# A change to a kernel

A Trainium2 kernel in raw Bass. Each change is traced through the code before it is run; then its result is given, and at the end why.

## The inputs

From the reference program:

~~~python
D_MODEL = 1024
BATCH = 1
SEQ = 128
DEPTH = 1
DEC_BATCH = 1
DEC_SEQ = 512
PAST_LEN = 128
GRID_W = 64
N_BRANCH = 4
BRANCH_WIDTH = D_MODEL // 4
FT_GROUPS = 4
FT_GROUP = BRANCH_WIDTH // FT_GROUPS
RW_HEAD = 64
RW_HEADS = BRANCH_WIDTH // RW_HEAD
RW_LORA_W = 32
RW_LORA_A = 32
RW_LORA_G = 64
RW_GN_EPS = 64e-5
GLA_HEADS = 4
GLA_DV = BRANCH_WIDTH // GLA_HEADS
GLA_DK = GLA_DV // 2
GLA_KEY_WIDTH = GLA_HEADS * GLA_DK
GLA_RANK = 16
GLA_TAU = 16.0
GLA_CHUNK = 64
CONV_W = 3
N_EXPERTS = 64
EXPERT_FF = 256
SHARED_FF = 256
TOP_K = 8
N_GROUPS = 8
TOPK_GROUPS = 4
ROUTED_SCALE = 2.5
MOE_BLOCK = 128
NORM_EPS = 1e-6
IN_SIZES = (BRANCH_WIDTH,
            BRANCH_WIDTH, BRANCH_WIDTH, BRANCH_WIDTH,
            2 * RW_LORA_W, 2 * RW_LORA_A, RW_LORA_G,
            GLA_KEY_WIDTH, GLA_KEY_WIDTH, BRANCH_WIDTH,
            2 * GLA_RANK, BRANCH_WIDTH,
            BRANCH_WIDTH, BRANCH_WIDTH, BRANCH_WIDTH,
            N_BRANCH * D_MODEL)
~~~

The reference program's inputs, by name, type and shape:

~~~text
x_prompt: float32 [1, 128, 1024]
x_sample: float32 [1, 512, 1024]
state_rwkv: float32 [1, 1, 2, 4, 64, 64]
state_gla: float32 [1, 1, 2, 4, 32, 64]
c: float32 [1, 1024]
c_ctx: float32 [1024]
w_mod: float32 [1, 1024, 6144]
b_mod: float32 [1, 6144]
g_norm_mix: float32 [1, 1024]
g_norm_ffn: float32 [1, 1024]
w_in: float32 [1, 1024, 6880]
rw_w0: float32 [1, 2, 256]
rw_w_up: float32 [1, 2, 32, 256]
rw_a0: float32 [1, 2, 256]
rw_a_up: float32 [1, 2, 32, 256]
rw_g_up: float32 [1, 64, 256]
rw_k_k: float32 [1, 256]
rw_k_a: float32 [1, 256]
rw_r_k: float32 [1, 4, 64]
rw_ln_w: float32 [1, 256]
rw_ln_b: float32 [1, 256]
gla_a_up: float32 [1, 2, 16, 128]
gla_a_b: float32 [1, 2, 128]
gla_norm: float32 [1, 256]
conv_w: float32 [1, 3, 256]
w_branch: float32 [1, 4, 256, 1024]
w_out: float32 [1, 1024, 1024]
w_router: float32 [1, 1024, 64]
b_router: float32 [1, 64]
we_gate: float32 [1, 64, 1024, 256]
we_up: float32 [1, 64, 1024, 256]
we_down: float32 [1, 64, 256, 1024]
ws_gate: float32 [1, 1024, 256]
ws_up: float32 [1, 1024, 256]
ws_down: float32 [1, 256, 1024]
g_final: float32 [1024]
~~~

## The kernel

This version passes the check below. Parts that the changes do not touch are left out, as marked.

~~~python
from contextlib import ExitStack
import numpy as np
import concourse.bass as bass
from concourse import mybir
F32, U32, I32 = mybir.dt.float32, mybir.dt.uint32, mybir.dt.int32
ALU = mybir.AluOpType
ACT = mybir.ActivationFunctionType
AX = mybir.AxisListType
P = 128
D = 1024
KD = D // P
T_LAT, T_CTX = 512, 128
T = T_LAT + T_CTX
NT = T // P
# ... lines 15 to 19 left out
N_MIX = 22
# ... lines 21 to 36 left out
    def link(self, ins):
        ins.then_inc(self.sem, 1)
        self.k += 1
        self.eng.wait_ge(self.sem, self.base + self.k)
# ... lines 41 to 83 left out
def norm_and_project(nc, m):
# ... lines 85 to 87 left out
    with Tools(nc, "norm_and_project") as a:
# ... lines 89 to 91 left out
        part = a.sb("mod_part", [P, 2, D])
# ... lines 93 to 116 left out
        with nc.Block() as block:
# ... lines 118 to 165 left out
            def _(act):
                act.wait_ge(cond_in, 16)
                act.wait_ge(c_ready, 1)
                act.activation(c_act[:, :, 0:2], c_raw[:], ACT.Sigmoid).then_inc(c_ready, 1)
# ... lines 170 to 179 left out
            def _(dve):
# ... lines 181 to 205 left out
                for i, r in enumerate(FIRST):
                    for h in range(2):
                        dve.wait_ge(mod_mm, 2 * i + h + 1)
                        dve.tensor_copy(part[:, i, h * 512:(h + 1) * 512], ps_mod[:, h, :]).then_inc(copied, 1)
# ... lines 210 to 223 left out
                for j, (r, h) in enumerate(halves):
# ... lines 225 to 228 left out
                    dve.tensor_copy(part[:, j % 2, 0:512], ps_mod[:, j % 2, :]).then_inc(copied, 1)
# ... lines 230 to 235 left out
            def _(pe):
# ... lines 237 to 246 left out
                def columns(i):
# ... lines 248 to 250 left out
                    for k in range(KD):
                        mm = pe.matmul(ps_cols[:, FIRST[i], k, :], part[:, i, k::KD], sel[:], start=True, stop=True)
                    mm.then_inc(cols_mm, 1)
                def summed(j):
# ... lines 255 to 257 left out
                    pe.matmul(ps_sum[:], sel[:], part[:, j % 2, 0:512], start=True, stop=True).then_inc(sum_mm, 1)
# ... lines 259 to 293 left out
def fourier_and_conv(nc, m):
    with Tools(nc, "fourier_and_conv") as a:
# ... lines 296 to 298 left out
        mixed = a.sb("ch_mixed", [P, NT, 2, 2 * P])
# ... lines 300 to 305 left out
        with nc.Block() as block:
# ... lines 307 to 312 left out
            def _(pe):
# ... lines 314 to 322 left out
                for c in range(2):
                    for t in range(CTX):
                        for part in range(2):
                            mm = pe.matmul(ps_lat[:, c, :], mixed[:, t, c, part * P:(part + 1) * P],
                                           lat_dft[:, t, part, :], start=(t + part == 0),
                                           stop=(t == CTX - 1 and part == 1))
                    mm.then_inc(tok_mm, 1)
                for c in range(2):
                    for part in range(2):
                        mm = pe.matmul(ps_ctx[:, c * P:(c + 1) * P], mixed[:, CTX, c, part * P:(part + 1) * P],
                                       ctx_dft[:, part, :], start=(part == 0), stop=(part == 1))
                mm.then_inc(tok_mm, 1)
            @block.scalar
            def _(act):
                for n in range(2 * NT):
                    act.wait_ge(ch_mm, n + 1)
                    act.activation(mixed[:, n // 2, n % 2, :], ps_ch[:, n % 2, 0:2 * P], ACT.Copy).then_inc(ch_out, 1)
# ... lines 340 to 367 left out
def project_and_prepare(nc, m, r):
    C0 = -float(np.exp(-0.5))
    KK_AT, ZW, ZA, GATE_AT, BONUS_AT = (10, 0), ((10, 1), (12, 1)), ((11, 0), (13, 0)), (17, 0), (17, 1)
    with Tools(nc, "rwkv_prepare") as a:
# ... lines 372 to 387 left out
        with nc.Block() as block:
# ... lines 389 to 404 left out
            def _(act):
# ... lines 406 to 408 left out
                def decays(d):
# ... lines 410 to 412 left out
                    for c in range(2):
                        s = act.activation(sg[:, c, :], z[:, c, 0:T], ACT.Sigmoid,
                                           bias=m.vec[:, W0 + 2 * d + c:W0 + 2 * d + c + 1])
                    s.then_inc(sg_ok, 1)
                def rates(d):
                    act.wait_ge(za_mm, d + 1)
                    for c in range(2):
                        s = act.activation(ag[:, c, :], z[:, c, 0:T], ACT.Sigmoid,
# ... lines 421 to 431 left out
                act.activation(pr[0:64, GDGA, :], pr[0:64, GDGA, :], ACT.Sigmoid).then_inc(squashed, 1)
# ... lines 433 to 555 left out
def rwkv_scan(nc, m, r):
# ... lines 557 to 563 left out
    with Tools(nc, "rwkv_scan") as a:
# ... lines 565 to 587 left out
        both = lambda d, b, k: ps[d][:, b, :].rearrange("p (n k t) -> p n k t", n=4, k=2)[:, :, k, :]
# ... lines 589 to 593 left out
        with nc.Block() as block:
# ... lines 595 to 634 left out
            def _(pe):
# ... lines 636 to 686 left out
                def turn(k):
                    src, dst, lo, hi = turns[k]
                    d, b = banks_of_turn[k % 4]
                    if k >= 4:
                        pe.wait_ge(turned_out, k - 3)
                    for q in range(lo, hi):
                        for c in range(2):
                            for par in range(2):
                                at = (q - lo) * 2 * C + c * C
                                mm = pe.matmul(ps[d][rows(par), b, at:at + C], src[rows(par), c, q * C:(q + 1) * C],
                                               ident(par), start=True, stop=True)
                    mm.then_inc(turned, 1)
# ... lines 699 to 763 left out
                for s in range(NT + 1):
# ... lines 765 to 774 left out
                    for li in range(1, NL + 1):
# ... lines 776 to 792 left out
                        if s == 0:
                            for k in range(3 * li - 3, 3 * li):
                                turn(k)
# ... lines 796 to 871 left out
            def _(dve):
# ... lines 873 to 899 left out
                def grow_state(n, d):
# ... lines 901 to 915 left out
                    elif n + 1 < 2 * NT:
# ... lines 917 to 963 left out
def gla_and_merge(nc, m):
# ... lines 965 to 978 left out
    with Tools(nc, "gla_and_merge") as a:
        two = lambda n, shape: [a.sb(f"{n}{d}", shape) for d in range(2)]
        w, hT, pr = m.merge_ring, m.hT_back, m.proj
        gate, part = a.sb("merge_gate", [P, 2, T]), a.sb("merge_part", [P, 2, T])
# ... lines 983 to 992 left out
        S = [late[:, 4 * T + d * BW:4 * T + (d + 1) * BW] for d in range(2)]
# ... lines 994 to 1020 left out
        with nc.Block() as block:
            @block.sync
            def _(sp):
# ... lines 1024 to 1035 left out
                for f in range(2, NF):
# ... lines 1037 to 1052 left out
                    if f == DENSE + 6:
                        sp.wait_ge(c_ready, 1)
                        sp.wait_ge(b_ready, 1)
                        sp.dma_start(m.w_out_sb, m.w_out[0].rearrange("(k p) n -> p k n", p=P)).then_inc(ahead, 16)
# ... lines 1057 to 1062 left out
            def _(pool):
# ... lines 1064 to 1076 left out
                def add(f):
# ... lines 1078 to 1080 left out
                    to = m.merged[:, TILES[f][1], :]
                    pool.tensor_add(to, to, part[:, f % 2, :]).then_inc(added, 1)
# ... lines 1083 to 1191 left out
            def _(act):
                ch = Chain(act, act_chain)
                def sigmoid(f):
# ... lines 1195 to 1197 left out
                    act.activation(gate[:, f % 2, :], logit(buf(f))[:, 0:T], ACT.Sigmoid).then_inc(gated, 1)
# ... lines 1199 to 1235 left out
                for j in range(ROUND_AT, 2 * NF):
# ... lines 1237 to 1241 left out
                    if j == TURN_AT:
                        turned(kdtok[:].rearrange("p d t n -> p (d t n)"), kd_mm, kd_out)
                        act.activation(sg, pr[:, GG:GG + 2, :], ACT.Sigmoid).then_inc(o_gate, 1)
# ... lines 1245 to 1254 left out
            def _(dve):
                ch = Chain(dve, dve_chain)
                mask = m.const[:, GBLK * P:(GBLK + 2) * P]
                def multiply(f):
# ... lines 1259 to 1262 left out
                    to = m.merged[:, i, :] if f < KD else part[:, f % 2, :]
# ... lines 1264 to 1359 left out
                for j in range(ROUND_AT, 2 * NF):
# ... lines 1361 to 1397 left out
                    if j == 2 * NF - 1:
                        dve.wait_ge(added, NF - 1 - KD)
                        dve.wait_ge(multiplied, NF)
                        to = m.merged[:, TILES[NF - 1][1], :]
                        ch.link(dve.tensor_add(to, to, part[:, (NF - 1) % 2, :]))
N_EXP, N_GRP, TOP_K, TOP_G, FF = 64, 8, 8, 4, 256
# ... lines 1404 to 1432 left out
def place_experts(m):
    gu, dn = m.slots[:, 0:SLOTS * GU], m.slots[:, SLOTS * GU:]
    m.w_gu = gu.rearrange("p (s j c k n) -> p s j c k n", s=SLOTS, j=2, c=2, k=KD // 2)
    m.w_dn = dn.rearrange("p (s k n) -> p s k n", s=SLOTS, k=2)
    free = flat(m.w_out_sb)
    part = lambda at, n: free[:, at:at + n]
    pairs = lambda ap: ap.rearrange("p (b f) -> p b f", b=2)
    m.exp_y, m.exp_xg = pairs(part(0, 2 * D)), pairs(part(2 * D, 2 * D))
    m.exp_xT = part(4 * D, 2 * D).rearrange("p (b k t) -> p b k t", b=2, k=KD)
    m.exp_sg, m.exp_hs, m.exp_hsT = (pairs(part(6 * D + 2 * FF * n, 2 * FF)) for n in range(3))
    m.wide = part(6 * D + 6 * FF, 4 * P).rearrange("p (j e) -> p j e", e=N_EXP)
    beyond = flat(m.proj[:])[:, KD * D + NT * D:]
    m.idx_all = beyond[:, 0:4 * IDX_BLOCKS].bitcast(U32).rearrange("p (r g) -> p r g", g=4)
    m.pos8 = beyond[:, 4 * IDX_BLOCKS:4 * IDX_BLOCKS + NT * TOP_K].rearrange("p (t j) -> p t j", t=NT)
    extra = m.extra[:]
    levels = m.const[:, LEV_F * P:ONES * P]
    m.score = levels[:, 0:NT * N_EXP].rearrange("p (t e) -> p t e", t=NT)
    m.wsum = levels[:, NT * N_EXP:NT * N_EXP + 1]
    m.product = extra[:, 0:TOP_K * N_EXP].rearrange("p (j e) -> p j e", e=N_EXP)
    m.iota_e, m.first_cap = extra[:, 512:512 + N_EXP], extra[:, 576:576 + 2 * N_EXP].rearrange("p (c e) -> p c e", c=2)
    m.idx_e = extra[:, 704:704 + NT * TOP_K].rearrange("p (t j) -> p t j", t=NT)
    m.shared_sg, m.shared_hs, m.shared_hsT = part(0, FF), pairs(part(FF, 2 * FF)), pairs(part(3 * FF, 2 * FF))
    m.list_f = part(5 * FF, 4 * P).rearrange("p (g q j) -> p g q j", g=4, q=4)
    m.list_u = part(5 * FF + 4 * P, P).bitcast(U32)
def output_and_route(nc, m):
    with Tools(nc, "output_and_route") as a:
        w_out = m.w_out_sb
        room = Room(m.slots[:, 0:3 * GU], m.slots[:, SLOTS * GU:SLOTS * GU + 3 * DN])
        w_r = room.take([P, KD, N_EXP])
        mod = room.take([P, 2, 3, D])
        sq = room.take([P, D])
        h2, h2_quarters = room.take([P, 2, D]), room.take([P, 2, D])
        h2T = [m.merged[:, :, t * P:(t + 1) * P] for t in range(NT)]
        ss, rms = room.take([P, NT]), room.take([P, NT])
        sg, hs, hsT = m.shared_sg, m.shared_hs, m.shared_hsT
        bias = room.take([P, N_EXP])
        rc = room.take([P, C_LAST])
        score = m.score
        sel, selm, chosen = room.take([P, N_EXP]), room.take([P, N_EXP]), room.take([P, NT, N_EXP])
        top, gs, g8, gm, pen = (room.take(s) for n, s in (("top", [P, N_GRP, 8]), ("gs", [P, 8]), ("g8", [P, 8]),
                                                       ("gm", [P, 8]), ("pen", [P, 8])))
        idx_u, idx_g, eq_g = room.take([P, 8], U32), room.take([P, 8]), room.take([P, TOP_G, N_GRP])
        e8, idx_e = room.take([P, 8]), m.idx_e
        eq = room.take([P, NT, TOP_K, N_EXP])
        wide = room.take([P, TOP_K, N_EXP])
        pos_in, pos8, addr = room.take([P, N_EXP]), m.pos8, room.take([P, NT, 8])
        addr_u, tok_u = room.take([P, NT, 8], U32), room.take([P, NT], U32)
        no_token = room.take([P, N_EXP * T // P], U32)
        cnt, key, tmp, hit = (room.take([P, N_EXP]) for n in ("cnt", "key", "tmpe", "hit"))
        cnt_p, key_p, rank_p = (room.take([P, 1]) for n in range(3))
        moved, by_rank = room.take([P, 2, N_EXP]), room.take([P, 2, N_EXP])
        over, above = room.take([P, 4, N_EXP]), room.take([P, 4, QUADS])
        limits, even, half = room.take([P, 1]), room.take([P, QUADS // 2]), room.take([P, 1])
        large, rounds, blocks, ends = (room.take([P, QUADS]), room.take([P, QUADS]), room.take([P, QUADS]),
                                       room.take([P, 3, QUADS]))
        past, past_end, quad, start, inside, large3 = (room.take([P, 3, QUADS]), room.take([P, 3, QUADS]), *(
            room.take([P, 3]) for n in range(4)))
        turns, turn, strip, edge, edges = (room.take([P, 2, 3]), room.take([P, 2]), room.take([P, 2, 4]), room.take([P, 2, 3]),
                                           room.take([P, 2, 4, 3]))
        size, size_turn, slot = room.take([P, 2, 3]), room.take([P, 2, 3]), room.take([P, 3, 4])
        rank, found = room.take([P, 3, 4]), room.take([P, 3, 4])
        at_rank = flat(eq)[:, 0:12 * N_EXP].rearrange("p (r e) -> p r e", r=12)
        before_round, done4, scal = room.take([P, 1]), room.take([P, 4]), room.take([P, len(COUNTS)])
        begin, first, of_expert, diag2 = (room.take([P, QUADS]), room.take([P, 4, QUADS]), room.take([P, 2]),
                                          room.take([P, 2, N_EXP]))
        list_row8 = room.take([P, 2, 4])
# ... lines 1499 to 1504 stand in the diff
            "w_in", "r_in", "mix_mm", "mix_out", "sq_ok", "ms_ok", "rms_ok", "h2_ok", "h2_store", "turned", "h2T_ok", "r_mm",
            "r_out", "gu_mm", "sig_ok", "hs_ok", "hs_turned", "hsT_ok", "y_mm", "y_out", "m_ok", "pos_mm", "pos_ok",
            "zeroed", "list_zero", "addr_ok", "scattered", "cnt_mm", "tab_ok", "tab_store", "tab_in", "chain",
            "quarters_ok", "move_ok", "move_mm", "row_ok", "row_mm")))
        list_rows, list_in = a.sems("e_list_rows", "e_list_in")
        iota_e, iota_p = rc[:, C_IOTA:C_IOTA + N_EXP], rc[:, C_P:C_P + 1]
        given = lambda at, n: rc[:, at:at + n]
        ident, ones, before = (m.const[:, n * P:(n + 1) * P] for n in (IDENT, ONES, LT))
        row = lambda ap, n: ap.unsqueeze(1).to_broadcast([P, n, ap.shape[1]])
        with nc.Block() as block:
            @block.sync
            def _(sp):
                for i, g in enumerate((0, 1)):
                    for j, r in enumerate((2, 3, 4)):
                        sp.dma_start(mod[:, g, j, :], m.mod_dram[g, r:r + 1, :].to_broadcast([P, D])
                                     ).then_inc(w_in, 16)
                sp.dma_start(w_r[:], m.w_router[0].rearrange("(p k) n -> p k n", k=KD)).then_inc(r_in, 16)
                sp.dma_start(bias[:], m.b_router.to_broadcast([P, N_EXP])).then_inc(r_in, 16)
                sp.dma_start(rc[:], m.route_constants).then_inc(r_in, 16)
                for c, ap in enumerate((m.ws_gate, m.ws_up)):
                    sp.dma_start(m.w_gu[:, SHARED, :, c].rearrange("p j k n -> p j (k n)"),
                                 ap[0].rearrange("(p j k) n -> p j (k n)", j=2, k=KD // 2)).then_inc(r_in, 16)
                sp.dma_start(m.w_dn[:, SHARED], m.ws_down[0].rearrange("(k p) n -> p k n", p=P)).then_inc(r_in, 16)
                for t in range(NT):
                    sp.wait_ge(quarters_ok, t + 1)
                    if t >= 1:
                        sp.wait_ge(h2_store, 16 * t)
                    sp.dma_start(m.h2_dram[t * P:(t + 1) * P, :], h2_quarters[:, t % 2, :]).then_inc(h2_store, 16)
                sp.wait_ge(tab_ok, 1)
                sp.dma_start(m.tab_dram, tab[0:MAX_ROUNDS, :]).then_inc(tab_store, 16)
                sp.wait_ge(tab_store, 16)
                sp.dma_start(m.table[:], m.tab_dram.rearrange("b c -> (b c)").unsqueeze(0)).then_inc(tab_in, 16)
                sp.wait_ge(tab_in, 16)
                sp.wait_ge(h2_store, 16 * NT)
            @block.gpsimd
            def _(pool):
                pool.memset(no_token[:], T).then_inc(zeroed, 1)
                pool.wait_ge(zeroed, 1)
                pool.dma_start(m.list_dram.rearrange("(p n) a -> p (n a)", p=P), no_token[:]).then_inc(list_zero, 16)
                pool.wait_ge(list_zero, 16)
                def quarters(t):
                    pool.wait_ge(h2_ok, t + 1)
                    if t >= 2:
                        pool.wait_ge(h2_store, 16 * (t - 1))
                    pool.tensor_copy(h2_quarters[:, t % 2, :].rearrange("p (q k i) -> p q i k", q=4, k=KD),
                                     h2[:, t % 2, :].rearrange("p (q i k) -> p q i k", q=4, k=KD)
                                     ).then_inc(quarters_ok, 1)
                def scatter(t):
                    pool.wait_ge(addr_ok, t + 1)
                    for j in range(TOP_K):
                        pool.indirect_dma_start(
                            m.list_dram, bass.IndirectOffsetOnAxis(ap=addr_u[:, t, j:j + 1], axis=0),
                            tok_u[:, t:t + 1], None).then_inc(scattered, 16)
                quarters(0)
                quarters(1)
                for t in range(NT):
                    if t >= 1:
                        scatter(t - 1)
                    if t + 2 < NT:
                        quarters(t + 2)
                scatter(NT - 1)
                pool.wait_ge(scattered, 16 * NT * TOP_K)
                pool.wait_ge(list_rows, 1)
                for g in range(4):
                    pool.indirect_dma_start(m.list_u[:, g * STRIP:(g + 1) * STRIP], None,
                                            m.list_dram.rearrange("(r p) c -> r (p c)", p=STRIP),
# ... lines 1571 to 1583 stand in the diff
                        pe.wait_ge(h2T_ok, t)
                    for k in range(KD):
                        mm = pe.transpose(ps_t[:, k * P:(k + 1) * P], h2[:, t % 2, k::KD], ident)
# ... lines 1587 to 1605 stand in the diff
                    pe.matmul(ps_r[:, 256:257], ones, chosen[:, t, 0:1], start=True, stop=True).then_inc(pos_mm, 1)
                def down(t):
                    pe.wait_ge(hs_ok, t + 1)
                    pe.wait_ge(h2T_ok, NT)
                    for k in range(2):
                        mm = pe.transpose(ps_t[:, k * P:(k + 1) * P], hs[:, t % 2, k * P:(k + 1) * P], ident)
                    mm.then_inc(hs_turned, 1)
                    pe.wait_ge(hsT_ok, t + 1)
                    pe.wait_ge(y_out, t)
                    for n in range(2):
                        for k in range(2):
# ... lines 1617 to 1636 stand in the diff
                    mm = pe.matmul(ps_r[:, 0:N_EXP], ones, chosen[:, t, :], start=(t == 0), stop=(t == NT - 1))
                mm.then_inc(cnt_mm, 1)
# ... lines 1639 to 1645 stand in the diff
            @block.scalar
            def _(act):
                def norm(t):
                    act.wait_ge(mix_out, t + 1)
                    act.activation(sq[:], m.x[:, t, :], ACT.Square, accum_out=ss[:, t:t + 1]).then_inc(sq_ok, 1)
                    act.wait_ge(ms_ok, t + 1)
                    act.activation(rms[:, t:t + 1], ss[:, t:t + 1], ACT.Sqrt).then_inc(rms_ok, 1)
                def turn(t):
                    act.wait_ge(turned, t + 1)
                    act.activation(h2T[t], ps_t[:].rearrange("p (k t) -> p k t", k=KD), ACT.Copy
                                   ).then_inc(h2T_ok, 1)
                def down(t):
                    act.wait_ge(hs_turned, t + 1)
                    act.activation(hsT[:, t % 2, :], ps_t[:, 0:FF], ACT.Copy).then_inc(hsT_ok, 1)
                    act.wait_ge(y_mm, t + 1)
                    act.activation(m.acc[:, t, :], ps_y[:], ACT.Copy).then_inc(y_out, 1)
                def gate(t):
                    act.wait_ge(gu_mm, t + 1)
                    act.wait_ge(hs_ok, t)
                    act.activation(sg[:], ps_gu[:, 0:FF], ACT.Sigmoid).then_inc(sig_ok, 1)
                norm(0)
# ... lines 1667 to 1680 stand in the diff
            @block.vector
            def _(dve):
                ch = Chain(dve, e_chain)
                def residual(t):
                    g = group(t)
                    dve.wait_ge(mix_mm, t + 1)
# ... lines 1687 to 1693 stand in the diff
                    dve.wait_ge(sq_ok, t + 1)
                    dve.tensor_scalar(ss[:, t:t + 1], ss[:, t:t + 1], 1.0 / D, EPS, ALU.mult, ALU.add
                                      ).then_inc(ms_ok, 1)
                    dve.wait_ge(rms_ok, t + 1)
                    ch.link(dve.reciprocal(rms[:, t:t + 1], rms[:, t:t + 1]))
                    ch.link(dve.scalar_tensor_tensor(out=h2[:, t % 2, :], in0=m.x[:, t, :], scalar=rms[:, t:t + 1],
                                                     in1=mod[:, g, 2, :], op0=ALU.mult, op1=ALU.mult))
                    dve.tensor_add(h2[:, t % 2, :], h2[:, t % 2, :], mod[:, g, 1, :]).then_inc(h2_ok, 1)
                def silu(t):
                    dve.wait_ge(sig_ok, t + 1)
                    if t >= 2:
                        dve.wait_ge(hs_turned, t - 1)
                    ch.link(dve.tensor_mul(hs[:, t % 2, :], sg[:], ps_gu[:, 0:FF]))
                    dve.tensor_mul(hs[:, t % 2, :], hs[:, t % 2, :], ps_gu[:, FF:]).then_inc(hs_ok, 1)
                def choose(t):
                    dve.wait_ge(r_out, t + 1)
                    ch.link(dve.tensor_add(sel[:], score[:, t, :], bias[:]))
                    for g in range(N_GRP):
                        s = dve.max(top[:, g, :], sel[:, g * 8:(g + 1) * 8])
                    ch.link(s)
                    ch.link(dve.tensor_add(gs[:], top[:, :, 0], top[:, :, 1]))
                    ch.link(dve.max(g8[:], gs[:]))
                    ch.link(dve.max_index(idx_u[:], g8[:], gs[:]))
                    ch.link(dve.tensor_copy(idx_g[:], idx_u[:]))
                    ch.link(dve.tensor_tensor(eq_g[:], iota_e[:, 0:N_GRP].unsqueeze(1).to_broadcast([P, TOP_G, N_GRP]),
                                              idx_g[:, 0:TOP_G].unsqueeze(2).to_broadcast([P, TOP_G, N_GRP]),
                                              ALU.is_equal))
                    ch.link(dve.tensor_reduce(gm[:], eq_g[:].rearrange("p j g -> p g j"), AX.X, ALU.add))
                    ch.link(dve.tensor_scalar(pen[:], gm[:], 1.0, 1e30, ALU.subtract, ALU.mult))
                    members = lambda ap: ap.rearrange("p (g e) -> p g e", e=8)
                    of_group = lambda ap: ap.unsqueeze(2).to_broadcast([P, N_GRP, 8])
                    ch.link(dve.tensor_mul(members(selm[:]), members(sel[:]), of_group(gm[:])))
                    ch.link(dve.tensor_add(members(selm[:]), members(selm[:]), of_group(pen[:])))
                    ch.link(dve.max(e8[:], selm[:]))
                    ch.link(dve.max_index(idx_u[:], e8[:], selm[:]))
                    ch.link(dve.tensor_copy(idx_e[:, t, :], idx_u[:]))
                    ch.link(dve.tensor_tensor(eq[:, t], row(iota_e, TOP_K),
                                              idx_e[:, t, :].unsqueeze(2).to_broadcast([P, TOP_K, N_EXP]),
                                              ALU.is_equal))
                    dve.tensor_reduce(chosen[:, t, :], eq[:, t].rearrange("p j e -> p e j"), AX.X, ALU.add
                                      ).then_inc(m_ok, 1)
                def places(t):
                    dve.wait_ge(pos_mm, t + 1)
                    dve.tensor_copy(pos_in[:], ps_r[:, 128:128 + N_EXP]).then_inc(pos_ok, 1)
                    dve.wait_ge(pos_ok, t + 1)
                    ch.link(dve.tensor_mul(wide[:], eq[:, t], row(pos_in[:], TOP_K)))
                    ch.link(dve.tensor_reduce(pos8[:, t, :], wide[:], AX.X, ALU.add))
                    ch.link(dve.scalar_tensor_tensor(out=addr[:, t, :], in0=idx_e[:, t, :], scalar=float(T),
                                                     in1=pos8[:, t, :], op0=ALU.mult, op1=ALU.add))
                    dve.tensor_copy(addr_u[:, t, :], addr[:, t, :]).then_inc(addr_ok, 1)
                dve.wait_ge(w_in, 16 * 6)
                residual(0)
                norm(0)
                dve.wait_ge(r_in, 16 * 6)
                ch.link(dve.tensor_copy(tok_u[:], rc[:, C_TOK:C_TOK + NT]))
# ... lines 1749 to 1763 stand in the diff
                ch.link(dve.tensor_copy(cnt[:], ps_r[:, 0:N_EXP]))
                ch.link(dve.scalar_tensor_tensor(out=key[:], in0=cnt[:], scalar=float(N_EXP), in1=given(C_REV, N_EXP),
                                                 op0=ALU.mult, op1=ALU.add))
                ch.link(dve.tensor_mul(tmp[:], cnt[:], ident[:, 0:N_EXP]))
                ch.link(dve.tensor_reduce(cnt_p[:], tmp[:], AX.X, ALU.add))
                ch.link(dve.scalar_tensor_tensor(out=key_p[:], in0=cnt_p[:], scalar=float(N_EXP), in1=given(C_REV_P, 1),
                                                 op0=ALU.mult, op1=ALU.add))
                ch.link(dve.tensor_scalar(hit[:], key[:], key_p[:], None, ALU.is_gt))
                ch.link(dve.tensor_reduce(rank_p[:], hit[:], AX.X, ALU.add))
                ch.link(dve.tensor_scalar(hit[:], iota_e, rank_p[:], None, ALU.is_equal))
                ch.link(dve.tensor_scalar(moved[:, 0, :], hit[:], cnt_p[:], None, ALU.mult))
                dve.tensor_scalar(moved[:, 1, :], hit[:], iota_p, None, ALU.mult).then_inc(move_ok, 1)
                dve.wait_ge(move_mm, 1)
                ch.link(dve.tensor_copy(flat(by_rank), ps_r[:, 0:2 * N_EXP]))
                by = lambda ap, *shape: ap.to_broadcast([P, *shape])
                ch.link(dve.tensor_tensor(over[:], by(by_rank[:, 0:1, :], 4, N_EXP),
                                          given(C_LIMIT, 4 * N_EXP).rearrange("p (r e) -> p r e", r=4), ALU.is_gt))
                ch.link(dve.tensor_reduce(above[:], over[:].rearrange("p r (j g) -> p r g j", j=4), AX.X, ALU.max))
                ch.link(dve.tensor_reduce(limits[:], above[:, 0, :], AX.X, ALU.add))
                ch.link(dve.tensor_scalar(even[:], given(C_EVEN, QUADS // 2), limits[:], None, ALU.is_lt))
                ch.link(dve.tensor_reduce(half[:], even[:], AX.X, ALU.add))
                ch.link(dve.tensor_scalar(half[:], half[:], 1.0, None, ALU.max))
                ch.link(dve.tensor_scalar(large[:], given(C_IOTA, QUADS), 0.5, half[:], ALU.mult, ALU.is_lt))
                ch.link(dve.tensor_reduce(rounds[:], above[:, 1:4, :].rearrange("p r g -> p g r"), AX.X, ALU.add))
                ch.link(dve.tensor_scalar(rounds[:], rounds[:], 1.0, None, ALU.add))
                ch.link(dve.scalar_tensor_tensor(out=blocks[:], in0=large[:], scalar=float(ROUND_SMALL), in1=rounds[:],
                                                 op0=ALU.add, op1=ALU.mult))
                for lane, of in enumerate((blocks, blocks, rounds)):
                    ch.link(dve.tensor_tensor_scan(ends[:, lane, :], ones[:, 0:QUADS], of[:], 0.0, ALU.mult, ALU.add))
                ch.link(dve.tensor_tensor(past[:], ends[:], by(given(C_LANE, 3).unsqueeze(2), 3, QUADS), ALU.is_le))
                ch.link(dve.tensor_reduce(quad[:], past[:], AX.X, ALU.add))
                ch.link(dve.tensor_mul(past_end[:], past[:], ends[:]))
                ch.link(dve.tensor_reduce(start[:], past_end[:], AX.X, ALU.max))
                ch.link(dve.tensor_sub(inside[:], given(C_LANE, 3), start[:]))
                ch.link(dve.tensor_scalar(large3[:], quad[:], 0.5, half[:], ALU.mult, ALU.is_lt))
                ch.link(dve.tensor_tensor(turns[:], by(inside[:, 0:2].unsqueeze(2), 2, 3),
                                          by(given(C_TURN, 3).unsqueeze(1), 2, 3), ALU.is_ge))
                ch.link(dve.tensor_reduce(turn[:], turns[:], AX.X, ALU.add))
                ch.link(dve.scalar_tensor_tensor(out=inside[:, 0:2], in0=turn[:], scalar=-float(ROUND_LARGE), in1=inside[:, 0:2],
                                                 op0=ALU.mult, op1=ALU.add))
                ch.link(dve.scalar_tensor_tensor(out=strip[:], in0=by(inside[:, 0:2].unsqueeze(2), 2, 4), scalar=4.0,
                                                 in1=by(given(C_J, 4).unsqueeze(1), 2, 4), op0=ALU.mult, op1=ALU.add))
                wider = by(large3[:, 0:2].unsqueeze(2), 2, 3)
                ch.link(dve.tensor_mul(edge[:], wider, by(given(C_EDGE_MORE, 3).unsqueeze(1), 2, 3)))
                ch.link(dve.tensor_add(edge[:], edge[:], by(given(C_EDGE, 3).unsqueeze(1), 2, 3)))
                ch.link(dve.tensor_tensor(edges[:], by(strip[:].unsqueeze(3), 2, 4, 3), by(edge[:].unsqueeze(2), 2, 4, 3),
                                          ALU.is_ge))
                ch.link(dve.tensor_reduce(slot[:, 0:2, :], edges[:], AX.X, ALU.add))
                ch.link(dve.tensor_copy(slot[:, 2, :], given(C_J, 4)))
                ch.link(dve.scalar_tensor_tensor(out=rank[:], in0=slot[:], scalar=float(QUADS), in1=by(quad[:].unsqueeze(2), 3, 4),
                                                 op0=ALU.mult, op1=ALU.add))
                ch.link(dve.tensor_tensor(at_rank[:], row(iota_e, 12), by(flat(rank).unsqueeze(2), 12, N_EXP), ALU.is_equal))
                ch.link(dve.tensor_mul(at_rank[:], at_rank[:], row(by_rank[:, 1, :], 12)))
                ch.link(dve.tensor_reduce(flat(found), at_rank[:], AX.X, ALU.add))
                ch.link(dve.tensor_mul(size[:], wider, by(given(C_SIZE_MORE, 3).unsqueeze(1), 2, 3)))
                ch.link(dve.tensor_add(size[:], size[:], by(given(C_SIZE, 3).unsqueeze(1), 2, 3)))
                ch.link(dve.tensor_mul(size_turn[:], by(turn[:].unsqueeze(2), 2, 3), by(given(C_TURN_SIZE, 3).unsqueeze(1), 2, 3)))
                ch.link(dve.tensor_sub(size[:], size_turn[:], size[:]))
                ch.link(dve.tensor_mul(edges[:], edges[:], by(size[:].unsqueeze(2), 2, 4, 3)))
                ch.link(dve.tensor_reduce(list_row8[:], edges[:], AX.X, ALU.add))
                ch.link(dve.tensor_add(list_row8[:], list_row8[:], strip[:]))
                ch.link(dve.scalar_tensor_tensor(out=list_row8[:], in0=by(turn[:].unsqueeze(2), 2, 4), scalar=float(LARGE[0]),
                                                 in1=list_row8[:], op0=ALU.mult, op1=ALU.add))
                ch.link(dve.tensor_scalar(list_row8[:], list_row8[:], 0.0, float(PARTS - 1), ALU.max, ALU.min))
                ch.link(dve.scalar_tensor_tensor(out=list_row8[:], in0=found[:, 0:2, :], scalar=float(PARTS), in1=list_row8[:],
# ... lines 1829 to 1865 left out
                silu(2)
                ch.link(dve.tensor_copy(m.iota_e, iota_e))
                dve.wait_ge(row_mm, 1)
                ch.link(dve.tensor_copy(m.first_cap, ps_r[:, 256:256 + 2 * N_EXP].rearrange("p (c e) -> p c e", c=2)))
# ... lines 1870 to 1872 left out
def combine(a, m, ps, rows_ready):
# ... lines 1874 to 1896 left out
    def on_gpsimd(pool):
        rows_ready(pool)
        for n in range(NT * TOP_K):
# ... lines 1900 to 1902 left out
            elif t >= LAPS:
# ... lines 1904 to 1927 left out
        ch = Chain(dve, chain)
# ... lines 1929 to 1958 left out
def experts(nc, m):
    Q = 4
    with Tools(nc, "experts") as a:
# ... lines 1962 to 1967 left out
        ps_y = a.ps("ps_y_b", [P, D])
# ... lines 1969 to 1971 left out
        gu_mm, y_mm = a.sems("b_gu_mm", "b_y_mm")
# ... lines 1973 to 1990 left out
        sum_sync, sum_gpsimd, sum_tensor, sum_scalar, sum_vector = combine(
            a, m, (ps_y[:], flat(ps_gu[:])), rows_ready)
        with nc.Block() as block:
            @block.sync
            def _(sp):
# ... lines 1996 to 2010 left out
                def next_gu(v, s):
                    e, used = expert(v, s), done(v - 1, s)
                    sp.wait_ge(gu_mm, used)
# ... lines 2014 to 2097 left out
            def _(pe):
# ... lines 2099 to 2101 left out
                def shared_gate_up(t):
                    pe.wait_ge(s_hs_ok, t - 3)
                    for k in range(KD):
                        mm = pe.matmul(ps_sgu[:], m.merged[:, k, t * P:(t + 1) * P], w_gu[:, SHARED, k // 4, :, k % 4, :],
# ... lines 2106 to 2140 left out
                def down(b, lap, slots, arrivals):
# ... lines 2142 to 2144 left out
                    for c in range(2):
                        pe.wait_ge(y_half_ok[c][1 - b], lap)
                        for k in range(2):
                            for s, lo, hi in tiles(slots):
                                mm = pe.matmul(ps_y[lo:hi, c * 512:(c + 1) * 512], hsT[:, b, k * P + lo:k * P + hi],
                                               w_dn[:, s, k, c * 512:(c + 1) * 512], start=(k == 0), stop=(k == 1))
                        mm.then_inc(y_mm, 1)
                def gate_up(b, lap, slots, arrivals, before):
                    pe.wait_ge(xT_ok[b], lap)
                    for s in sorted(set(slots)):
                        pe.wait_ge(gu_in[s], arrivals)
                    pe.wait_ge(hsT_ok[b], lap)
                    for k in range(KD):
                        if before and k == KD - 2:
                            turn_hs(*before[0:2])
                        for s, lo, hi in tiles(slots):
                            mm = pe.matmul(ps_gu[lo:hi, b, :].rearrange("p (c n) -> p c n", c=2), xT[:, b, k, lo:hi],
                                           w_gu[:, s, k // 4, :, k % 4, :], start=(k == 0), stop=(k == KD - 1))
                    mm.then_inc(gu_mm, 1)
                def rounds(sizes, many, lap, v, before):
                    of_strip = sum(((s,) * n for s, n in enumerate(sizes)), ())
                    per = len(of_strip) // Q
                    for n in range(per * many):
# ... lines 2168 to 2170 left out
                        gate_up(n % 2, at, slots, arrivals, before)
# ... lines 2172 to 2190 left out
            def _(act):
                n = laps(act)
                def gate(b, i):
                    act.wait_ge(gu_mm, 2 * i + b + 1)
                    act.activation(sg[:, b, :], ps_gu[:, b, 0:FF], ACT.Sigmoid).then_inc(sig_ok[b], 1)
                def copy_y(b, i):
                    act.wait_ge(y_mm, 4 * i + 2 * b + 2)
                    act.wait_ge(y_store[b], 16 * i)
                    act.activation(y[:, b, 512:D], ps_y[:, 512:D], ACT.Copy).then_inc(y_half_ok[1][b], 1)
# ... lines 2200 to 2209 left out
                def shared_gate(t):
                    act.wait_ge(s_gu_mm, t - 2)
                    act.wait_ge(s_hs_ok, t - 3)
                    act.activation(m.shared_sg, ps_sgu[:, 0, :], ACT.Sigmoid).then_inc(s_sig, 1)
# ... lines 2214 to 2235 left out
            def _(dve):
# ... lines 2237 to 2241 left out
                def turn_x(b, i):
                    dve.wait_ge(gathered[b], 16 * Q * i + 16 * Q)
                    dve.wait_ge(gu_mm, 2 * i + b - 1)
# ... lines 2245 to 2252 left out
                def copy_y(b, i):
                    dve.wait_ge(y_mm, 4 * i + 2 * b + 1)
                    dve.wait_ge(y_store[b], 16 * i)
                    dve.tensor_copy(y[:, b, 0:512], ps_y[:, 0:512]).then_inc(y_half_ok[0][b], 1)
# ... lines 2257 to 2271 left out
                def weights_of(t):
                    ch.link(dve.tensor_tensor(m.wide, row(m.iota_e), m.idx_e[:, t, :].unsqueeze(2).to_broadcast(
                        [P, TOP_K, N_EXP]), ALU.is_equal))
                    ch.link(dve.tensor_mul(m.product, m.wide, row(m.score[:, t, :])))
# ... lines 2276 to 2308 left out
                for blk in range(12):
# ... lines 2310 to 2315 left out
                    elif blk == NT:
                        rows_done()
                    elif blk <= 2 * NT:
# ... lines 2319 to 2325 left out
def trunk_kernel(nc, dram):
# ... lines 2327 to 2337 left out
    m.w_out, m.w_router, m.b_router, m.we_gate = (
        dram["w_out"], dram["w_router"], dram["b_router"], dram["we_gate"])
# ... lines 2340 to 2353 left out
    with Tools(nc, "trunk_kernel") as whole:
# ... lines 2355 to 2357 left out
        with ExitStack() as branch_life:
# ... lines 2359 to 2365 left out
            m.merged = whole.sb("merged", [P, KD, T])
# ... lines 2367 to 2378 left out
            with nc.sbuf_tensor("slots", [P, SLOTS * (GU + DN)], F32) as slots:
# ... lines 2380 to 2409 left out
    ch = np.kron(np.eye(2), one)
# ... lines 2411 to 2417 left out
def pack_inputs(v):
# ... lines 2419 to 2421 left out
    mix = np.concatenate([cols(0, 1152), cols(1152, 64), cols(1728, 16), zeros(16), cols(1744, 16), zeros(16),
                          cols(1216, 512), cols(1760, 1024)], axis=2)
    mix = mix.reshape(P, KD, N_MIX, P).transpose(2, 0, 1, 3).reshape(N_MIX, P, KD * P)
# ... lines 2425 to 2434 left out
    return {"w_mix": c(mix), "w_merge": c(merge), "vectors": c(vectors), "cond": c(cond), "lora": c(lora),
# ... lines 2436 to 2453 left out
_INS = ["x_prompt", "x_sample", "state_rwkv", "state_gla", "w_mod", "b_mod", "g_norm_mix", "g_norm_ffn",
        "rw_g_up", "gla_a_up", "w_out", "w_router", "b_router", "we_gate", "we_up", "we_down",
# ... lines 2456 to 2475 left out
~~~

## The check

Each version is built for the chip and then run in the instruction-level simulator with its race detector on. The run must end, and the outputs must be finite and agree with the reference within bounds. A version can fail by a data race, a semaphore race, a deadlock, NaN or inf, wrong values, a read of memory that it has not written, or a refusal by the build. The simulator fills memory that was never written with NaN and refuses most reads of bytes that still belong to an earlier tile.

## Change 1, to the kernel above

~~~diff
--- before.py
+++ after.py
@@ -1499,6 +1499,7 @@
         tab = room.take([P, TAB], I32)
         ps_mix, ps_t, ps_r = a.ps("ps_mix", [P, D]), a.ps("ps_t2", [P, D]), a.ps("ps_r", [P, 512])
         ps_gu, ps_y = a.ps("ps_gu", [P, 2 * FF]), a.ps("ps_y", [P, D])
+        mixed = (ps_mix, ps_y)
         (w_in, r_in, mix_mm, mix_out, sq_ok, ms_ok, rms_ok, h2_ok, h2_store, turned, h2T_ok, r_mm, r_out, gu_mm, sig_ok,
          hs_ok, hs_turned, hsT_ok, y_mm, y_out, m_ok, pos_mm, pos_ok, zeroed, list_zero, addr_ok, scattered, cnt_mm,
          tab_ok, tab_store, tab_in, e_chain, quarters_ok, move_ok, move_mm, row_ok, row_mm) = a.sems(*(f"e_{n}" for n in (
@@ -1571,13 +1572,14 @@
                                             bass.IndirectOffsetOnAxis(ap=m.list_row[:, g:g + 1], axis=0)).then_inc(list_in, 16)
             @block.tensor
             def _(pe):
-                def mix(t):
-                    pe.wait_ge(mix_out, t)
-                    for n in range(2):
-                        for k in range(KD):
-                            mm = pe.matmul(ps_mix[:, n * 512:(n + 1) * 512], m.merged[:, k, t * P:(t + 1) * P],
-                                           w_out[:, k, n * 512:(n + 1) * 512], start=(k == 0), stop=(k == KD - 1))
-                    mm.then_inc(mix_mm, 1)
+                def mix(t, n):
+                    if t >= 2:
+                        pe.wait_ge(mix_out, t - 1)
+                    for k in range(KD):
+                        mm = pe.matmul(mixed[t % 2][:, n * 512:(n + 1) * 512], m.merged[:, k, t * P:(t + 1) * P],
+                                       w_out[:, k, n * 512:(n + 1) * 512], start=(k == 0), stop=(k == KD - 1))
+                    if n == 1:
+                        mm.then_inc(mix_mm, 1)
                 def turn(t):
                     pe.wait_ge(h2_ok, t + 1)
                     if t >= 1:
@@ -1587,19 +1589,21 @@
                     mm.then_inc(turned, 1)
                 def route(t):
                     pe.wait_ge(h2T_ok, t + 1)
-                    pe.wait_ge(pos_ok, t)
+                    pe.wait_ge(r_out, t)
                     for k in range(KD):
                         mm = pe.matmul(ps_r[:, 0:N_EXP], h2T[t][:, k, :], w_r[:, k, :],
                                        start=(k == 0), stop=(k == KD - 1))
                     mm.then_inc(r_mm, 1)
-                def gate_up(t):
+                def gate_up(t, part):
                     pe.wait_ge(hs_ok, t)
-                    for k in range(KD):
+                    for k in part:
                         mm = pe.matmul(ps_gu[:].rearrange("p (c n) -> p c n", c=2), h2T[t][:, k, :],
                                        m.w_gu[:, SHARED, k // 4, :, k % 4, :], start=(k == 0), stop=(k == KD - 1))
-                    mm.then_inc(gu_mm, 1)
+                    if k == KD - 1:
+                        mm.then_inc(gu_mm, 1)
                 def place(t):
                     pe.wait_ge(m_ok, t + 1)
+                    pe.wait_ge(pos_ok, t)
                     pe.matmul(ps_r[:, 128:128 + N_EXP], before, chosen[:, t, :], start=True, stop=(t == 0))
                     for u in range(t):
                         pe.matmul(ps_r[:, 128:128 + N_EXP], ones, chosen[:, u, :], start=False, stop=(u == t - 1))
@@ -1617,20 +1621,26 @@
                             mm = pe.matmul(ps_y[:, n * 512:(n + 1) * 512], hsT[:, t % 2, k * P:(k + 1) * P],
                                            m.w_dn[:, SHARED, k, n * 512:(n + 1) * 512], start=(k == 0), stop=(k == 1))
                     mm.then_inc(y_mm, 1)
-                mix(0)
-                mix(1)
+                for t in range(2):
+                    mix(t, 0)
+                    mix(t, 1)
                 turn(0)
                 pe.wait_ge(r_in, 16 * 6)
-                for t in range(NT):
+                for t in range(NT - 1):
                     if t + 2 < NT:
-                        mix(t + 2)
+                        mix(t + 2, 0)
                     else:
-                        gate_up(t + 2 - NT)
+                        gate_up(0, range(KD // 2))
                     if t >= 1:
                         place(t - 1)
                     route(t)
-                    if t + 1 < NT:
-                        turn(t + 1)
+                    if t + 2 < NT:
+                        mix(t + 2, 1)
+                    turn(t + 1)
+                gate_up(0, range(KD // 2, KD))
+                place(NT - 2)
+                route(NT - 1)
+                gate_up(1, range(KD))
                 place(NT - 1)
                 pe.wait_ge(pos_ok, NT)
                 for t in range(NT):
@@ -1639,7 +1649,7 @@
                 pe.wait_ge(move_ok, 1)
                 pe.matmul(ps_r[:, 0:2 * N_EXP], ones, flat(moved), start=True, stop=True).then_inc(move_mm, 1)
                 down(0)
-                gate_up(2)
+                gate_up(2, range(KD))
                 down(1)
                 pe.wait_ge(row_ok, 1)
                 pe.matmul(ps_r[:, 256:256 + 2 * N_EXP], ones, flat(diag2), start=True, stop=True).then_inc(row_mm, 1)
@@ -1667,14 +1677,14 @@
                 norm(1)
                 turn(0)
                 for t in range(NT):
+                    act.wait_ge(r_mm, t + 1)
+                    act.activation(score[:, t, :], ps_r[:, 0:N_EXP], ACT.Sigmoid).then_inc(r_out, 1)
+                    if t + 1 < NT:
+                        turn(t + 1)
                     if t + 2 < NT:
                         norm(t + 2)
                     else:
                         gate(t + 2 - NT)
-                    act.wait_ge(r_mm, t + 1)
-                    act.activation(score[:, t, :], ps_r[:, 0:N_EXP], ACT.Sigmoid).then_inc(r_out, 1)
-                    if t + 1 < NT:
-                        turn(t + 1)
                 down(0)
                 gate(2)
                 down(1)
@@ -1687,7 +1697,7 @@
                     if t >= 2:
                         dve.wait_ge(quarters_ok, t - 1)
                         dve.wait_ge(turned, t - 1)
-                    ch.link(dve.tensor_mul(h2[:, t % 2, :], ps_mix[:], mod[:, g, 0, :]))
+                    ch.link(dve.tensor_mul(h2[:, t % 2, :], mixed[t % 2][:], mod[:, g, 0, :]))
                     dve.tensor_add(m.x[:, t, :], m.x[:, t, :], h2[:, t % 2, :]).then_inc(mix_out, 1)
                 def norm(t):
                     g = group(t)
@@ -1749,15 +1759,14 @@
                 residual(1)
                 norm(1)
                 for t in range(NT):
+                    if t >= 1:
+                        places(t - 1)
+                    if t == NT - 1:
+                        silu(0)
+                    choose(t)
                     if t + 2 < NT:
                         residual(t + 2)
-                    if t >= 1:
-                        places(t - 1)
-                    if t + 2 < NT:
                         norm(t + 2)
-                    elif t + 2 == NT:
-                        silu(0)
-                    choose(t)
                 places(NT - 1)
                 silu(1)
                 dve.wait_ge(cnt_mm, 1)
~~~

### Trace

1. The diff, hunk by hunk.
 - Hunk 1: `mixed = (ps_mix, ps_y)`, an alias. No new allocation.
 - Hunk 2: `mix(t, n)` makes one 512-column half of `mixed[t % 2]`. It waits `mix_out` only for t >= 2, and increments `mix_mm` at n == 1.
 - Hunk 3: `route` waits `r_out` t instead of `pos_ok` t. `gate_up` takes a range of k, and `place` gains `pos_ok` t.
 - Hunk 4: new PE order, with `mix(t + 2, ...)` split around place and route, and `gate_up(0)` split in two.
 - Hunk 5: `gate_up(2, range(KD))`.
 - Hunk 6: ACT does the score and `turn(t + 1)` before `norm(t + 2)` or `gate`.
 - Hunk 7: the residual reads `mixed[t % 2]`.
 - Hunk 8: the DVE does places, then silu(0) at t = 4, then choose, then residual and norm.

2. PSUM layout. ps_mix takes 2 banks, ps_t 2, ps_r 1 ([P, 512] fp32 = 2048 bytes), ps_gu 1 and ps_y 2, which is 8 of 8 as before. Every half of `mixed` is one whole bank, so each matmul stays inside a bank.

3. Is a `mixed` buffer rewritten before the residual has read it? `pe.wait_ge(mix_out, t - 1)` gives mix(2) mix_out >= 1 (residual(0) read ps_mix), mix(3) >= 2 (residual(1) read ps_y) and mix(4) >= 3 (residual(2) read ps_mix). The increment sits on the `m.x` add, issued after `ch.link` waited for the multiply that read PSUM. mix(0) and mix(1) use different buffers and need no wait. While the DVE reads ps_mix for residual(2), PE may write ps_y for mix(3), which is other banks. Ordered.

4. Does the later use of ps_y in `down` meet residual(3)'s read? `down(0)` has `pe.wait_ge(h2T_ok, NT)`, that is 5. The fifth increment follows turn(4), which needs h2_ok 5, which the DVE issues after residual(4), itself after the linked read of residual(3). Closed by that wait.

5. h2T[t] is `m.merged[:, :, t * P:(t + 1) * P]`, the operand of mix(t). ACT writes h2T[t] only after `turned` t + 1. PE issues turn(t + 1) after mix(t + 1, 0) and mix(t + 1, 1) in every trip: turn(1) comes after mix(1, 1), turn(2) in trip 1 after mix(2, 1) of trip 0, turn(4) in trip 3 after mix(4, 1) of trip 2. The Trainium skill's TensorE page says matmuls start and complete in program order, so the merged columns have been read.

6. Accumulation groups. The two halves of mix(t) lie in different banks and each runs k = 0..7 unbroken, so no start flag of another group clears their bits. gate_up(0) is split: k = 0..3 in trip 3, k = 4..7 after the loop. Between them come place(2), route(3) and turn(4), in ps_r and ps_t. ps_gu is alone in its bank, so its bits survive. `if k == KD - 1` increments gu_mm once, at the second half. In ps_r, route and place groups each run unbroken on PE; place's `start=True` clears bits of a finished route group, which harms no data.

7. Deadlock, run by hand.
 - Trip 0. PE: mix(2, 0) on mix_out 1, route(0) on h2T_ok 1, mix(2, 1), turn(1) on h2_ok 2. ACT: r_mm 1, turn(1), then norm(2) on mix_out 3. DVE: choose(0), then residual(2) on mix_mm 3. All are supplied.
 - Trip 1. PE place(0) needs m_ok 1 (choose(0)), route(1) needs h2T_ok 2 and r_out 1, and turn(2) needs h2_ok 3, which needs ACT norm(2), placed before ACT's wait for r_mm 2. The DVE's places(0) needs pos_mm 1, from PE before route(1).
 - Trip 3. PE: half of gate_up(0), place(2) on m_ok 3 and pos_ok 2, route(3), turn(4) on h2_ok 5.
 - Tail. gu_mm 1 feeds ACT gate(0), so the DVE's silu(0) gets sig_ok 1. place(3) needs m_ok 4 and gives pos_mm 4 to places(3). route(4) needs r_out 4. gate_up(1) needs hs_ok 1 from silu(0). place(4) needs m_ok 5 from choose(4), whose r_out 5 ACT gives before gate(1).
 No cycle.

8. Now the moved wait. `route(t)` used to hold `pe.wait_ge(pos_ok, t)`. PE issues `place(t - 1)` and then `route(t)`. place(t - 1) ends with `.then_inc(pos_mm, 1)`, on which the DVE runs `dve.tensor_copy(pos_in[:], ps_r[:, 128:128 + N_EXP]).then_inc(pos_ok, 1)`. Does anything now hold route(t) until that copy is done?

9. With t = 1: place(0) has waited m_ok 1, and pos_mm becomes 1. route(1) waits h2T_ok 2 and r_out 1. r_out 1 was already reached, since choose(0) needed it for m_ok 1. h2T_ok 2 comes from ACT turn(1), which needs turned 2 and so h2_ok 2, from the DVE's norm(1), before choose(0). places(0) is later in the DVE's queue, behind choose(0), residual(2) and norm(2). So neither wait says anything about the copy in places(0).

10. The two accesses are thus free to coincide: PE writes `ps_r[:, 0:N_EXP]` (bytes 0..255 of the bank), while the DVE reads bytes 512..767 of the same 2 KiB bank, on all 128 partitions. The bytes are disjoint, but the Trainium skill's PSUM page says two engines in one bank and quadrant collide even at disjoint columns, are not arbitrated, and mostly return wrong data to the reader. The new `pe.wait_ge(pos_ok, t)` in place(t) comes one PE step too late: place(1) waits pos_ok 1, but route(1) precedes it.

11. A middle trip, t = 3: place(2) raises pos_mm 3, route(3) waits h2T_ok 4 and r_out 3, met by turn(3) and by the score that choose(2) used. pos_ok 3 is needed by neither. The last, t = 4, has the same pair: place(3), then route(4) on h2T_ok 5 and r_out 4. turn(4) depends on norm(4), before places(2) and places(3) on the DVE. Unordered for all t from 1 to 4.

12. A second pair follows. After route(t), ACT reads `ps_r[:, 0:N_EXP]` on r_mm t + 1, while places(t - 1) may still read columns 128..191. Both are reads on one bank by two engines, which that page also counts as a collision. Formerly pos_ok t stood before route(t) and so before this read.

13. The remaining places in ps_r: place(t) against ACT's score read is ordered by m_ok t + 1, behind choose(t)'s r_out t + 1. The count matmuls follow `pe.wait_ge(pos_ok, NT)`. ps_gu: gate(0) reads after gu_mm 1, and gate_up(1) waits hs_ok 1.

14. Weighing. The double-buffered mix, the split gate_up and the new queue orders hold and nothing deadlocks. The finding is route(t) beside the DVE's read of the same bank, with the ACT read behind it; nothing in the semaphores orders them on any trip from 1. A detector that compared only bytes would miss it, and this is the main doubt. The forecast is a PSUM bank conflict between route(1) and places(0), reported as a data race.

Verdict before the run: it fails with a data race (chance of passing: 18 in 100).

### Result

The version failed with a data race.

~~~text
PsumBankConflict: PSUM bank conflict (core 0): DVE READ(ps_r_6760) and the earlier PE WRITE(ps_r_6760) both use PSUM bank 4, partitions 0-31, and nothing orders them: the earlier instruction is PE instruction #3698 and engine DVE is only synchronized with PE instructions through #3690.
Prior Instruction I-7060 :  PE Matmult out=[dt.float32@ps_r_6760_set:[[512, 128], [1, 64]]] in=[dt.float32@slots_set+448:[[24576, 128], [1, 64]], dt.float32@merged_4855_set+4608:[[5120, 128], [1, 128]]] start_tensor_calc=False stop_tensor_calc=True tile_size=(128, 128) tile_position=(0, 0)  update:S[output_and_route_e_r_mm]++1
Current Instruction I-7375 : DVE TensorCopy wait:S[output_and_route_e_pos_mm]>=1 out=[dt.float32@slots_set+12130:[[24576, 128], [1, 64]]] in=[dt.float32@ps_r_6760_set+128:[[512, 128], [1, 64]]]  update:S[output_and_route_e_pos_ok]++1
~~~

## Trying a fix

Steps 8 to 10 found this: PE #3698 is k = 7 of `route(1)` (4608 = 7 * 640 + 128, 448 = 7 * 64), `place(0)` ends at #3690, and the DVE copy at `ps_r` +128 is `places(0)`. `route` needs `pos_ok` t back; that also orders step 12's pair.

~~~diff
--- before.py
+++ after.py
@@ -1591,4 +1591,5 @@
                     pe.wait_ge(h2T_ok, t + 1)
                     pe.wait_ge(r_out, t)
+                    pe.wait_ge(pos_ok, t)
                     for k in range(KD):
                         mm = pe.matmul(ps_r[:, 0:N_EXP], h2T[t][:, k, :], w_r[:, k, :],
~~~

`pos_ok` t is raised by the completed copy in `places(t - 1)`, so `route(t)` and the following ACT score read come after it. The risk is a cycle: `places(t - 1)` needs `pos_mm` t from `place(t - 1)`, issued before `route(t)`, and stands before `choose(t)`; the DVE's earlier `residual(t + 1)` and `norm(t + 1)` need only `mix(t + 1, 1)` and ACT's preceding trip. No cycle appears. A hidden fault in left-out lines is the remaining, small risk. Chance of passing: 92 in 100.

The patched version passed the check.

The pass confirms the cure: `route(t)` now waits for the copy in `places(t - 1)`. This gives up their overlap, so that part of the moved wait is taken back. `r_out` t before it, and `pos_ok` t in `place(t)`, are already met. The forecast's "need only `mix(t + 1, 1)` and ACT's preceding trip" is false: from t = 1, `residual(t + 1)` also waits `quarters_ok` t and `turned` t. The patched version was not run on a chip.

## Why change 1 failed

The deciding rule, in the message and on the PSUM page of the Trainium skill, goes by bank and 32-partition quadrant, so disjoint columns of `ps_r` do not help. Before the change, `pe.wait_ge(pos_ok, t)` in `route(t)` protected these lines. On a chip that page gives an error notification and mostly wrong data for a reader that collides, so harm is possible whenever the two overlap (not run).

The trace in hindsight. Steps 8 to 10 decided it and hold: they name the moved wait, the pair `route(1)` and `places(0)`, and the bank rule. The doubt in step 14, that a detector might compare only bytes, is settled: it goes by bank and partitions. Step 12's second pair, ACT's score read beside the same copy, was not reported; the patched version orders it, because `route(t)` there waits `pos_ok` t before `r_mm` rises. The split `gate_up(0)`, the double-buffered mix and the queue orders stand in the patched version, which passed in the simulator; no run tested any of them alone.

To carry over. When a wait moves from one user of a shared PSUM bank to another, list every engine's access to that bank between the old place and the new one, and ask which semaphore still orders each pair from two different engines that share a 32-partition quadrant of it, even where the columns are disjoint.
